# A change to a kernel

A Trainium2 kernel in raw Bass. Each change is traced through the code before it is run; then its result is given, and at the end why.

## The inputs

From the reference program:

~~~python
D_MODEL = 1024
BATCH = 1
SEQ = 1024
DEPTH = 1
POOL_WINDOWS = (2, 4, 8, 16)
POOL_GROUP = D_MODEL // 8
POOL_WIDTH = POOL_GROUP * len(POOL_WINDOWS)
N_HEADS = 8
HEAD_DIM = 64
ATTN_WIDTH = N_HEADS * HEAD_DIM
KV_LATENT = 128
IDX_HEADS = 8
IDX_DIM = 64
TOPK_MAX = 256
Q_BLOCK = 128
D_FF = 4 * D_MODEL
NUM_BUCKETS = 32
MAX_DISTANCE = 128
MAX_EXACT = NUM_BUCKETS // 2
ALPHA = (2 * DEPTH) ** 0.25
BETA = (8 * DEPTH) ** -0.25
LN_EPS = 1e-5
MIX_WIDTH = POOL_WIDTH + ATTN_WIDTH
SPLIT_SIZES = (POOL_WIDTH, ATTN_WIDTH, KV_LATENT, IDX_HEADS * IDX_DIM, IDX_DIM, IDX_HEADS)
D_IN = sum(SPLIT_SIZES)
SPLIT_POINTS = tuple(int(v) for v in np.cumsum(SPLIT_SIZES)[:-1])
kernel_name = "hymba_pool_dsa_deepnorm_trunk"
_drawn_inputs = setup_inputs
def setup_inputs(seed: int = 0) -> dict:
    key = jax.random.key(seed)
    ks = jax.random.split(key, 20)
    def nrm(k, shape, scale):
        return jax.random.normal(k, shape, jnp.float32) * scale
    L = DEPTH
    return {
        "x": nrm(ks[0], (BATCH, SEQ, D_MODEL), 1.0),
        "emb_ln_g": 1.0 + nrm(ks[1], (D_MODEL,), 0.02),
        "emb_ln_b": nrm(ks[2], (D_MODEL,), 0.02),
        "rel_bias": nrm(ks[3], (NUM_BUCKETS, N_HEADS), 0.5),
        "w_in": nrm(ks[4], (L, D_MODEL, D_IN), D_MODEL ** -0.5),
        "pool_w": nrm(ks[5], (L, len(POOL_WINDOWS), POOL_GROUP, POOL_GROUP), POOL_GROUP ** -0.5),
        "pool_scale": 1.0 + nrm(ks[6], (L, POOL_WIDTH), 0.02),
        "kv_norm_g": 1.0 + nrm(ks[7], (L, KV_LATENT), 0.02),
        "w_uk": nrm(ks[8], (L, KV_LATENT, N_HEADS, HEAD_DIM), KV_LATENT ** -0.5),
        "w_uv": nrm(ks[9], (L, KV_LATENT, N_HEADS, HEAD_DIM), KV_LATENT ** -0.5 * BETA),
        "w_o": nrm(ks[10], (L, MIX_WIDTH, D_MODEL), MIX_WIDTH ** -0.5 * BETA),
        "ln1_g": 1.0 + nrm(ks[11], (L, D_MODEL), 0.02),
        "ln1_b": nrm(ks[12], (L, D_MODEL), 0.02),
        "w_up": nrm(ks[13], (L, D_MODEL, D_FF), D_MODEL ** -0.5),
        "w_down": nrm(ks[14], (L, D_FF, D_MODEL), D_FF ** -0.5 * BETA),
        "ln2_g": 1.0 + nrm(ks[15], (L, D_MODEL), 0.02),
        "ln2_b": nrm(ks[16], (L, D_MODEL), 0.02),
    }
def setup_inputs(seed=0):
    import zlib
    import numpy as np
    out = dict(_drawn_inputs(seed))
    spreads = {}
    factors = {'emb_ln_b': 2.691,
     'rel_bias': 6.246,
     'pool_scale': 8.0,
     'kv_norm_g': 8.0,
     'ln1_g': 2.713,
     'ln1_b': 2.799,
     'ln2_g': 2.853,
     'ln2_b': 2.857}
    for name, (base, spread) in spreads.items():
        noise = np.random.default_rng([zlib.crc32(name.encode()), seed]).standard_normal(out[name].shape)
        drawn = base * np.exp(spread * noise) if base else spread * noise
        out[name] = __import__('jax').numpy.asarray(drawn.astype(out[name].dtype))
    for name, factor in factors.items():
        out[name] = (out[name] * factor).astype(out[name].dtype)
    return out
~~~

## The kernel

This version passes the check below. Parts that the changes do not touch are left out, as marked.

~~~python
from contextlib import ExitStack
import numpy as np
import concourse.bass as bass
from concourse import mybir
F32 = mybir.dt.float32
F32R = mybir.dt.float32r
ALU = mybir.AluOpType
ACT = mybir.ActivationFunctionType
P = 128
S = 1024
D = 1024
KT = D // P
CHUNK = 512
CB = CHUNK // P
NB = S // P
HEADS = 8
HD = 64
LAT = 128
WINDOWS = (2, 4, 8, 16)
TOPK = 256
FF = 4 * D
NBUCKET = 32
MAX_DIST = 128
ALPHA = 2.0 ** 0.25
EPS = 1e-5
NEG = -1.0e30
TAKEN = -3.0e38
HIST = 16
NEAR = 2 * P
FWIN = NEAR + P
COL_U, COL_Q, COL_C, COL_IQ = 0, 512, 1024, 1152
COL_IK = COL_IQ + HEADS * HD
COL_IW = COL_IK + HD
KEYW = HD + HEADS
GT = 8
GROUPS = FF // P // GT
GUNITS = 2 * GT
KB = 1024
def bucket_differences():
    n = np.maximum(NEAR - 1 - np.arange(FWIN), 0)
    exact = NBUCKET // 2
    large = exact + (np.log(np.maximum(n, 1) / exact) / np.log(MAX_DIST / exact) * exact).astype(np.int64)
    bucket = np.where(n < exact, n, np.minimum(large, NBUCKET - 1))
    hot = (np.arange(NBUCKET)[:, None] == bucket[None, :]).astype(np.float32)
    hot[NBUCKET - 1] -= 1.0
    return hot
def chunk_uses(c):
    uses = [("ik", c), ("c", c)] + (["wuk", "bias"] if c == 0 else []) + [("iq", c, 0), ("iw", c), ("cR", c)] + [("iq", c, p) for p in (1, 2, 3)] + [("cT", c)]
    return uses + tokens_queries(c)
def tokens_queries(c):
    order = ("u0 u1 u2 po0 u3 po1 q0 po2 q1 po3 q2 q3", "q0 q1 q2 u0 u1 u2 po0 u3 po1 q3 po2 po3")[c]
    return [(name[:-1], c, int(name[-1])) for name in order.split()]
def psum_uses():
    def attention(c):
        out = []
        for step in range(32 * c, 32 * c + 32 + 5):
            out += attention_step(c, step)
        return out
# ... lines 59 to 68 left out
def attention_step(c, step):
    lo, hi = 32 * c, 32 * c + 32
    out = []
    if step % 2 == 1 and lo <= step - 3 < hi:
        out += [("pv", (step - 3) // 2)]
    uv = [("uv", (step - 4) // 2)] if step % 2 == 0 and lo <= step - 4 < hi else []
    transposes = []
    if step < hi:
        i = step // HEADS
        transposes = [("tr", step, t) for t in range((i + 4) // 4)]
    out += uv + transposes if c else transposes + uv
    if step % HEADS == 4 and lo <= step - 12 < hi:
        out += [("aT", (step - 12) // HEADS)]
    return out
LAST_STEP = 32 + 5
def layer(nc, x, emb_ln_g, emb_ln_b, rel_bias, w_in, pool_w, pool_scale, kv_norm_g, w_uk, w_uv, w_o,
          ln1_g, ln1_b, w_up, w_down, ln2_g, ln2_b, buckets, spill, bias_rows, out):
    uses = psum_uses()
    G = {name: k for k, name in enumerate(uses)}
    TR = {name: n + 1 for n, name in enumerate(name for name in uses if name[0] == "tr")}
    EV = {name: sum(1 for n in uses[:k + 1] if n[0] != "proj") for name, k in G.items()}
# ... lines 90 to 96 left out
    with ExitStack() as ctx:
        def sb(name, shape, dt=F32):
            return ctx.enter_context(nc.sbuf_tensor(name, shape, dt))
        def sem(name):
            return ctx.enter_context(nc.semaphore(name))
        g_bank = [ctx.enter_context(nc.psum_tensor(f"g_bank{i}", [P, 512], F32)) for i in range(4)]
        wide = [ctx.enter_context(nc.psum_tensor(f"wide{i}", [P, 1024], F32)) for i in range(2)]
        def bank(name):
            if name[0] == "x1T" and name[2] == 1:
                return g_bank[(G[name] - name[3] + 2 + name[3] % 2) % 4]
            return g_bank[G[name] % 4]
        arena_at = -(-nc.sbuf_base // 32) * 32
        sb("arena", [P, (arena_at - nc.sbuf_base + int(104.25 * KB)) // 4])
        def part(name, kb, shape, dt=F32):
            return nc.alloc_sbuf_tensor_at(name, shape, dt, offset=arena_at + int(kb * KB))
# ... lines 112 to 192 left out
        def pair_slot(tiles, v):
            return tiles[0][:, CB * (v % 2):CB * (v % 2) + CB, :, :] if v < 16 else tiles[v % 2][:, :, :, :]
        def k_columns(w):
            return w[:, :].rearrange("p (k n) -> p k n", k=KT)
        def k_pairs(w):
            return w[:, :].rearrange("p (k n) -> p k n", k=2)
# ... lines 199 to 205 left out
        wdown_in = sem("wdown_in")
        rows_in = sem("rows_in")
        spilled = sem("spilled")
        bias_out = sem("bias_out")
# ... lines 210 to 224 left out
        proj_full = sem("proj_full")
        emb_rows = sem("emb_rows")
        emb_gain_in = sem("emb_gain_in")
        stage_in = sem("stage_in")
# ... lines 229 to 269 left out
        y_added = sem("y_added")
        units = []
        for c in range(2):
            units += [("ik", c), ("c", c)] + [("iq", c, p) for p in range(4)]
            units += [name for name in tokens_queries(c) if name[0] != "po"]
        for c in range(2):
            units += [("wo", c, nh, u) for nh in range(2) for u in range(4)]
            units += [("mlp", c, j) for j in range(GROUPS * GUNITS)]
        U = {name: n for n, name in enumerate(units)}
        dve_lo = [n for n in units if n in (("ik", 0), ("c", 0), ("iq", 0, 0), ("iq", 0, 1), ("iq", 0, 2), ("iq", 0, 3))
                  or n[:2] == ("mlp", 1) or n[:3] == ("wo", 1, 1)]
        pool_lo = [n for n in units if n not in dve_lo]
        LO = {name: (lo_dve, n + 1) for n, name in enumerate(dve_lo)}
        LO.update({name: (lo_pool, n + 1) for n, name in enumerate(pool_lo)})
        def parked(name):
            if name[0] == "wo" and name[2] == 1:
                return wo_hi[name[1]][name[3]], wo_lo[name[1]][name[3]]
            if name[:2] == ("mlp", 1) and name[2] >= GROUPS * GUNITS - 4:
                return end_hi[name[2] % 4], end_lo[name[2] % 4]
            return None
        ringed = [name for name in units if not parked(name)]
        R = {name: n for n, name in enumerate(ringed)}
        def hi_tile(name):
            return parked(name)[0] if parked(name) else whi[R[name] % 2]
        def lo_tile(name):
            return parked(name)[1] if parked(name) else wlo[R[name] % 2]
        def arrivals(n):
            return 16 * (n // 4 + 1)
        def parts_of(name, w):
            return k_columns(w)[:, :, 0:KEYW] if name[0] == "ik" else w[:, :]
        def wait_unit_done(eng, c, g, j, past=0):
            if j < GT:
                eng.wait_ge(g_full, g * GT + (past * GT + EV[("mlp", c, 0)] + j))
                return
            nh, u = divmod(j - GT, 4)
            if u < 3:
                eng.wait_ge(unit_used, g * 6 + (6 * (GROUPS * c + past) + 3 * nh + u + 1))
            else:
                eng.wait_ge(wide_full, g * 8 + (8 * (GROUPS * c + past) + 4 * nh + 4))
        def wait_product(eng, name):
            if name[0] == "mlp":
                wait_unit_done(eng, name[1], name[2] // GUNITS, name[2] % GUNITS)
            elif name[0] != "wo":
                eng.wait_ge(g_full, EV[name])
            elif name[3] == 3:
                eng.wait_ge(proj_full, 8 * name[1] + CB)
            else:
                eng.wait_ge(wo_used, 3 * name[1] + name[3] + 1)
        def split_lo(eng, name, sem_lo, at=None):
            n = U[name]
            eng.wait_ge(hi_ready, n + 1 if at is None else at)
            eng.tensor_tensor(parts_of(name, lo_tile(name)), parts_of(name, wring[n % 4]),
                              parts_of(name, hi_tile(name)).bitcast(F32), ALU.subtract).then_inc(sem_lo, 1)
        EMB0, EMB1, LN1_0, LN1_1, LN2_0, LN2_1 = range(6)
        LN2_UNIT = GT + 1
        LAST_ROWS = [(b, slice(0, D)) for b in range(CB - 1)] + [(CB - 1, slice(0, 512)), (CB - 1, slice(512, D))]
        block = ctx.enter_context(nc.Block())
        @block.sync
        def _(sp):
            def load_unit(name):
                n = U[name]
                slot = wring[n % 4]
                if n >= 4:
                    sp.wait_ge(*LO[units[n - 4]])
                if name[0] == "wo":
                    _, c, nh, u = name
                    sp.dma_start(k_pairs(slot), wod[:, 2 * u:2 * u + 2, nh * 512:nh * 512 + 512]).then_inc(ring_in[n % 4], 16)
# ... lines 337 to 341 left out
            def load_gains(g, b):
                sp.dma_start(gains[:, 0, :], g.to_broadcast([P, D])).then_inc(gains_in, 16)
                sp.dma_start(gains[:, 1, :], b.to_broadcast([P, D])).then_inc(gains_in, 16)
            def load_mlp(c):
                first = U[("mlp", c, 0)]
                sem_lo, lo_base = LO[("mlp", c, 0)]
                sp.wait_ge(*LO[units[first - 1]])
                for g in range(GROUPS):
                    for j in range(GUNITS):
                        load_mlp_unit(c, g, j)
                        if c == 1:
                            if (g, j) == (0, 6):
                                sp.wait_ge(x1_rows, 2 * CB)
                                load_gains(ln2_g, ln2_b)
                            if j == 8 and g:
                                store(g - 1)
                            continue
                        if (g, j) == (0, 8):
                            sp.wait_ge(proj_full, 2 * CB)
                            sp.wait_ge(relu_ready, 48)
                            sp.dma_start(emb_rows_g[:, 0, :], emb_ln_g.rearrange("(o d) -> o d", o=1).to_broadcast([P, D])).then_inc(emb_gain_in, 16)
                            sp.dma_start(emb_rows_g[:, 1, :], emb_ln_b.rearrange("(o d) -> o d", o=1).to_broadcast([P, D])).then_inc(emb_gain_in, 16)
                        if j == 8:
                            load_stage(g)
                        if j == 4 and g:
                            store_stage(g - 1)
                if c:
                    store(CB - 1)
                    return
                store_stage(CB - 1)
            def load_stage(b):
                sp.wait_ge(spilled, 16 * (NB + max(b - 1, 0)))
                sp.dma_start(emb_stage[:, b % 2, :], spilld[CB + b]).then_inc(stage_in, 16)
            def store_stage(b):
                sp.wait_ge(emb_rows, CB + b + 1)
                sp.dma_start(spilld[CB + b], emb_stage[:, b % 2, :]).then_inc(spilled, 16)
            def load_mlp_unit(c, g, j):
                first = U[("mlp", c, 0)]
                sem_lo, lo_base = LO[("mlp", c, 0)]
# ... lines 381 to 390 left out
            def store(b):
                sp.wait_ge(out_rows, b + 1)
                sp.dma_start(outd[b], rows[:, b, :]).then_inc(stored, 16)
            def load_units(names):
                for name in names:
                    load_unit(name)
            for b in range(CB):
                sp.dma_start(rows[:, b, :], xd[b]).then_inc(x_in[b], 16)
            sp.dma_start(vec_rows[0:8, :], emb_ln_g.rearrange("(k p) -> k p", p=P)).then_inc(small_in, 16)
            sp.dma_start(vec_rows[8:16, :], emb_ln_b.rearrange("(k p) -> k p", p=P)).then_inc(small_in, 16)
            sp.dma_start(vec_rows[16:20, :], pool_scale.rearrange("o (k p) -> (o k) p", p=P)).then_inc(small_in, 16)
            sp.dma_start(vec_rows[20:21, :], kv_norm_g).then_inc(small_in, 16)
            load_unit(units[0])
            load_unit(units[1])
            load_unit(units[2])
            load_unit(units[3])
            sp.dma_start(wuk_raw[:, :], w_uk.rearrange("o c h d -> (o c) (h d)")).then_inc(late_in, 16)
            sp.dma_start(relb[:, :], rel_bias).then_inc(late_in, 16)
            sp.dma_start(hots[:, :], buckets).then_inc(late_in, 16)
            sp.dma_start(wuv[:, :], w_uv.rearrange("o c h d -> (o c) (h d)")).then_inc(late_in, 16)
            sp.dma_start(poolw[:, :, :], pool_w.rearrange("o g c d -> c (o g) d")).then_inc(late_in, 16)
            load_gains(emb_ln_g.rearrange("(o d) -> o d", o=1), emb_ln_b.rearrange("(o d) -> o d", o=1))
            load_units(units[4:7])
            for b in range(CB):
                sp.wait_ge(xhat_ready, b + 1)
                sp.dma_start(spilld[b], rows[:, b, :]).then_inc(spilled, 16)
            sp.wait_ge(spilled, 16 * CB)
            sp.wait_ge(g_full, EV[("xT", 0, KT - 1)])
            for b in range(CB):
                sp.dma_start(rows[:, b, :], xd[CB + b]).then_inc(x_in[CB + b], 16)
            sp.wait_ge(bias_row_ready, 1)
            sp.dma_start(bias_rows, bias_row[:, :]).then_inc(bias_out, 16)
            sp.wait_ge(bias_out, 16)
            sp.dma_start(near_up[:, :, :], bass.AP(tensor=bias_rows.tensor, offset=0, ap=[[1, P], [FWIN, HEADS], [1, NEAR]])
                         ).then_inc(bias_in, 16)
            load_units(units[7:U[("iq", 1, 3)]])
            for b in range(CB):
                sp.wait_ge(xhat_ready, CB + b + 1)
                sp.dma_start(spilld[CB + b], rows[:, b, :]).then_inc(spilled, 16)
            sp.wait_ge(spilled, 16 * NB)
            sp.wait_ge(g_full, EV[("xT", 1, KT - 1)])
            for b in range(CB):
                sp.dma_start(rows[:, b, :], spilld[b]).then_inc(rows_in, 16)
            load_units(units[U[("iq", 1, 3)]:U[("wo", 0, 1, 0)]])
            sp.wait_ge(emb_rows, CB)
            load_gains(ln1_g, ln1_b)
            load_units(units[U[("wo", 0, 1, 0)]:U[("mlp", 0, 0)]])
            load_mlp(0)
            load_units(units[U[("wo", 1, 0, 0)]:U[("wo", 1, 1, 0)]])
            sp.wait_ge(spilled, 16 * (NB + CB))
            sp.wait_ge(masked, 64)
            for b in range(CB):
                sp.dma_start(score[:, b, :], spilld[CB + b]).then_inc(rows_in, 16)
            load_units(units[U[("wo", 1, 1, 0)]:U[("mlp", 1, 0)]])
            load_mlp(1)
            for n, (b, at) in enumerate(LAST_ROWS):
                sp.wait_ge(out_rows, CB + n + 1)
                sp.dma_start(outd[CB + b][:, at], score[:, b, at]).then_inc(stored, 16)
            sp.wait_ge(stored, 16 * (NB + 1))
        def pooling(eng, c, link):
            for g, w in enumerate(WINDOWS):
                u = uT[:, g % 2, :]
                eng.wait_ge(g_evac, EV[("u", c, g)])
                link(eng.tensor_copy(u[:, 0:HIST], hist[:, g, :]))
                src, reach = u, 1
                while reach < w:
                    dst = win[:, (reach.bit_length() - 1) % 2, :]
                    link(eng.tensor_tensor(dst[:, reach:HIST + CHUNK], src[:, reach:HIST + CHUNK],
                                           src[:, 0:HIST + CHUNK - reach], ALU.add))
                    src, low, reach = dst, reach, 2 * reach
                    if reach < w:
                        link(eng.tensor_copy(dst[:, 0:low], u[:, 0:low]))
                done = pooledT[:, g % 2, :]
                if g >= 2:
                    eng.wait_ge(g_full, EV[("po", c, g - 2)])
                if c == 0:
                    link(eng.tensor_tensor(done[:, 0:w - 1], src[:, HIST:HIST + w - 1], recip_count[:, 0:w - 1], ALU.mult))
                    link(eng.tensor_copy(hist[:, g, :], u[:, CHUNK:CHUNK + HIST]))
                    link(eng.tensor_tensor(done[:, 0:w - 1], done[:, 0:w - 1], u[:, HIST:HIST + w - 1], ALU.subtract))
                at = w - 1 if c == 0 else 0
                eng.scalar_tensor_tensor(out=done[:, at:CHUNK], in0=src[:, HIST + at:HIST + CHUNK], scalar=1.0 / w,
                                         in1=u[:, HIST + at:HIST + CHUNK], op0=ALU.mult, op1=ALU.subtract)\
                    .then_inc(pooled_ready, 1)
                yield g
        def x_lo(eng, what, c, sem_lo, affine=None):
            for k in range(KT):
                if affine and k % 2:
                    gain, bias = affine
                    eng.wait_ge(g_evac, EV[(what, c, k)])
                    eng.tensor_scalar(val[:, k % 2, :], bank((what, c, k))[:, :], gain[:, k:k + 1], bias[:, k:k + 1],
                                      ALU.mult, ALU.add).then_inc(val_ready, 1)
                    eng.wait_ge(val_ready, (0 if what == "xT" else 4 + 4 * c) + k // 2 + 1)
                eng.wait_ge(g_evac, EV[(what, c, k)])
                eng.tensor_tensor(xlo[:, k, :], val[:, k % 2, :], xhi[:, k, :].bitcast(F32), ALU.subtract).then_inc(sem_lo, 1)
        def projection_steps():
            return [(0, u, b) for u in range(4) for b in range(CB)] + [(1, u, b) for b in range(CB) for u in range(4)]
        def dot_of(n):
            return (n // HEADS + 2, n % HEADS) if n < 16 else ((n - 16) % CB + CB, (n - 16) // CB)
        def dots_after(c, nh, u, b):
            return [16 + 4 * u + b] if c == 0 and nh == 0 else []
        def rows_of(c):
            return score if c else rows
        def mlp_dots(j):
            return (range(32, 34), range(34, 36), range(36, 42), range(42, 48))[j] if j < 4 else ()
        def x1_at(tile, half, kp):
            return tile[:, 2 * kp:2 * kp + 2, half * 2 * P:half * 2 * P + 2 * P]
        def x1_bank(name):
            return bank(name)[:, :].rearrange("p (k t) -> p k t", k=2)
        def x1_lo(eng, c, half, pieces):
            for kp in pieces:
                name = ("x1T", c, half, kp)
                eng.wait_ge(g_evac, EV[name])
                eng.tensor_tensor(x1_at(xlo, half, kp), x1_bank(name), x1_at(xhi, half, kp).bitcast(F32), ALU.subtract)\
                    .then_inc(x_lo_dve, 1)
        def keys_queries_lo(eng, c, link, between=None):
            eng.wait_ge(g_evac, EV[("ik", c)])
            at = slice(c * CHUNK, (c + 1) * CHUNK)
# ... lines 508 to 510 left out
            for p in range(4):
# ... lines 512 to 521 left out
                if p == 2:
# ... lines 523 to 525 left out
                    eng.wait_ge(lat_lo_ready, c + 1)
        def mlp_lo(eng, c, g, last, before=None):
            sem_lo = LO[("mlp", c, 0)][0]
            for j in range(GUNITS):
# ... lines 530 to 532 left out
                    split_lo(eng, ("mlp", c, g * GUNITS + j + 2), sem_lo)
                elif not last:
                    split_lo(eng, ("mlp", c, (j + 2) % GUNITS), sem_lo, g * GUNITS + (U[("mlp", c, 0)] + j + 3))
# ... lines 536 to 540 left out
        def _(pool):
# ... lines 542 to 563 left out
            def link(ins):
                steps[0] += 1
                ins.then_inc(pool_steps, 1)
                pool.wait_ge(pool_steps, steps[0])
            def inverse_std(l, blocks=range(CB)):
                eps = EPS / ALPHA ** 2 if l in (LN2_0, LN2_1) else EPS
                for b in blocks:
                    n = 4 * l + b
                    pool.wait_ge(stats_ready, n + 1)
                    pool.tensor_scalar(rstd[:, n:n + 1], mean_var[:, n, 1:2], eps, None, ALU.add).then_inc(var_eps, 1)
                    pool.wait_ge(var_eps, n + 1)
                    pool.tensor_tensor(rstd[:, n:n + 1], rstd[:, n:n + 1], power[:, :], ALU.pow).then_inc(rstd_ready, 1)
            def latents_inverse_rms(c):
                at = slice(CB * c, CB * c + CB)
                pool.wait_ge(csum_ready, CB * c + CB)
                link(pool.tensor_scalar(crstd[:, at], csum[:, at], 1.0 / LAT, EPS, ALU.mult, ALU.add))
                pool.tensor_tensor(crstd[:, at], crstd[:, at], power[:, :].to_broadcast([P, CB]), ALU.pow)\
                    .then_inc(crstd_ready, 1)
            def diagonals(blocks):
                for i in blocks:
                    pool.wait_ge(score_added, 8 * (i - 2) + 8 if i < CB else 48)
                    diag = score[:, i % CB, i * P:(i + 1) * P]
                    pool.affine_select(out=diag, in_=diag, compare_op=ALU.is_ge, fill=TAKEN, base=0,
                                       pattern=[[-1, P]], channel_multiplier=1).then_inc(diag_masked, 1)
            def head_masks(c):
                pool.wait_ge(g_full, EV[("po", 1, 3)])
                for m in range(32 * c, 32 * c + 32):
                    i, h = divmod(m, HEADS)
                    length = (i + 1) * P
                    near = min(NEAR, length)
                    if h == 0 and i >= 2:
                        pool.wait_ge(mask_ready, i - 1)
                    if m >= 2:
                        pool.wait_ge(masked, m - 1)
                    if h < 2 and length > NEAR:
                        pool.tensor_copy(mask[:, m % 2, 0:length - NEAR], score[:, i % CB, 0:length - NEAR])
                    pool.tensor_tensor(mask[:, m % 2, length - near:length], score[:, i % CB, length - near:length],
                                       near_bias[:, h, NEAR - near:NEAR], ALU.add).then_inc(mask_full, 1)
            def emb_gains():
                pool.wait_ge(gains_in, 32)
                for b in range(CB):
                    pool.wait_ge(rows_in, 16 * (b + 1))
                    link(pool.tensor_tensor(rows[:, b, :], rows[:, b, :], gains[:, 0, :], ALU.mult))
                    yield b
                    pool.tensor_tensor(rows[:, b, :], rows[:, b, :], gains[:, 1, :], ALU.add).then_inc(emb_rows, 1)
                    yield b
            def staged_gains(b):
                pool.wait_ge(emb_gain_in, 32)
                pool.wait_ge(stage_in, 16 * (b + 1))
                row = emb_stage[:, b % 2, :]
                link(pool.tensor_tensor(row, row, emb_rows_g[:, 0, :], ALU.mult))
                pool.tensor_tensor(row, row, emb_rows_g[:, 1, :], ALU.add).then_inc(emb_rows, 1)
            def add_y(c, g, nh):
                pool.wait_ge(g_full, EV[("x1T", c, 1, KT // 2 - 1)])
                for b in range(CB):
                    pool.wait_ge(y_evac, g * 8 + (8 * GROUPS * c + 4 * nh + b + 1 + CB))
                    piece = rows_of(c)[:, b, nh * 512:nh * 512 + 512]
                    pool.tensor_tensor(piece, piece, y_stage[:, b, :], ALU.add).then_inc(y_added, 1)
            def lo(*names):
                for name in names:
                    split_lo(pool, name, lo_pool)
            inverse_std(EMB0)
            latents_inverse_rms(0)
            lo(*units[U[("u", 0, 0)]:U[("q", 0, 2)]])
            inverse_std(EMB1, [0])
            lo(("q", 0, 2))
            inverse_std(EMB1, [1])
            lo(("q", 0, 3))
            inverse_std(EMB1, [2, 3])
            diagonals((2, 3))
            lo(("ik", 1), ("c", 1))
            x_lo(pool, "xT", 1, x_lo_pool)
            lo(("iq", 1, 0), ("iq", 1, 1))
            def ahead(p):
                if p == 1:
                    latents_inverse_rms(1)
                unit = units[U[("iq", 1, p)] + 2]
                lo(unit)
                pool.wait_ge(*LO[unit])
            pool.wait_ge(*LO[("iq", 1, 1)])
            keys_queries_lo(pool, 1, link, ahead)
            gained = emb_gains()
            for name in units[U[("iq", 1, 3)] + 3:U[("wo", 0, 0, 2)]]:
                lo(name)
                next(gained)
            head_masks(0)
            lo(*units[U[("wo", 0, 0, 2)]:U[("mlp", 0, 0)]])
            lo(("mlp", 0, 0), ("mlp", 0, 1))
            inverse_std(LN1_0)
            def add_at(c, g):
                def before(j):
                    if j in (GT + 3, GT + 7):
                        add_y(c, g, (j - GT) // 4)
                    if j == GT + 5:
                        staged_gains(g)
                return before
            def first_group(j):
                if j == 4:
                    diagonals((4, 5, 6, 7))
                add_at(0, 0)(j)
            for g in range(GROUPS):
                mlp_lo(pool, 0, g, g == GROUPS - 1, first_group if g == 0 else add_at(0, g))
            lo(("wo", 1, 0, 0), ("wo", 1, 0, 1))
            head_masks(1)
            lo(("wo", 1, 0, 2), ("wo", 1, 0, 3))
            inverse_std(LN1_1)
            for g in range(GROUPS):
                inverse_std(LN2_0, [g])
                if g < GROUPS - 1:
                    add_y(1, g, 0)
                    add_y(1, g, 1)
            inverse_std(LN2_1)
        @block.vector
        def _(dve):
            n_steps = [0]
            def chain(ins):
                n_steps[0] += 1
                ins.then_inc(dve_steps, 1)
                dve.wait_ge(dve_steps, n_steps[0])
            def statistics(l, b):
                nc.vector.bn_stats(stats[:, b, 0:6], rows[:, b, 0:512])
                chain(nc.vector.bn_stats(stats[:, b, 6:12], rows[:, b, 512:1024]))
                nc.vector.bn_aggr(mean_var[:, 4 * l + b, :], stats[:, b, :]).then_inc(stats_ready, 1)
            def normalize(l, c):
                for b in range(CB + 1):
                    if b < CB:
                        dve.wait_ge(x_in[CB * c + b], 16)
                        statistics(l, b)
                    if b > 0:
                        n = 4 * l + b - 1
                        dve.wait_ge(rstd_ready, n + 1)
                        nc.vector.tensor_scalar(rows[:, b - 1, :], rows[:, b - 1, :], mean_var[:, n, 0:1], rstd[:, n:n + 1],
                                                ALU.subtract, ALU.mult).then_inc(xhat_ready, 1)
                    yield b
            def out_norm_first(c, l, b, at=slice(0, D)):
                dve.wait_ge(gains_in, 32 * 3)
                dve.wait_ge(stats_ready, 4 * l + b + 1)
                y = rows_of(c)[:, b, at]
                chain(nc.vector.scalar_tensor_tensor(out=y, in0=y, scalar=mean_var[:, 4 * l + b, 0:1], in1=gains[:, 0, at],
                                                     op0=ALU.subtract, op1=ALU.mult))
            def out_norm_second(c, l, b, at=slice(0, D)):
                n = 4 * l + b
                y = rows_of(c)[:, b, at]
                dve.wait_ge(rstd_ready, n + 1)
                nc.vector.scalar_tensor_tensor(out=y, in0=y, scalar=rstd[:, n:n + 1], in1=gains[:, 1, at],
                                               op0=ALU.mult, op1=ALU.add).then_inc(out_rows, 1)
            def add_score(n):
# ... lines 711 to 716 left out
                if h == 0:
                    nc.vector.tensor_scalar(s, relu_sb[:, n % 2, 0:length], idx_w[:, i, h:h + 1], None, ALU.mult)\
                        .then_inc(score_added, 1)
                else:
# ... lines 721 to 724 left out
            PAIR_STEPS = 2 + 4 * (P // 8) + 2 * (TOPK // 8 - P // 8)
            def mask_of(i, w):
                s = score[:, i % CB, 0:(i + 1) * P]
                chain(nc.vector.tensor_tensor(s, w, s, ALU.is_equal))
                nc.vector.tensor_scalar(s, s, NEG, None, ALU.mult).then_inc(mask_ready, 1)
            def select_pair():
                w = [work[:, 0:3 * P], work[:, 3 * P:7 * P]]
                drop, rounds = P // 8, TOPK // 8
                dve.wait_ge(diag_masked, 2)
                nc.vector.tensor_scalar(w[0], score[:, 2, 3 * P - 1::-1], -1.0, None, ALU.mult).then_inc(topk_steps, 1)
                nc.vector.tensor_copy(w[1], score[:, 3, 0:4 * P]).then_inc(topk_steps, 1)
                with dve.Fori(0, drop) as r:
# ... lines 737 to 773 left out
            def mask_logits(m):
                i, h = divmod(m, HEADS)
                length = (i + 1) * P
                dve.wait_ge(logits_full, m + 1)
                dve.wait_ge(mask_full, m + 1)
                if m >= 2:
                    i2 = (m - 2) // HEADS
                    dve.wait_ge(g_full, EV[("tr", m - 2, (i2 + 4) // 4 - 1)])
                nc.vector.tensor_tensor_reduce(logit[:, m % 2, 0:length], wide[m % 2][:, 0:length],
                                               mask[:, m % 2, 0:length], -1.0, -TAKEN, ALU.add, ALU.min,
                                               neg_max[:, m % 2:m % 2 + 1]).then_inc(masked, 1)
            def probabilities_lo(m):
                i = m // HEADS
                for t in range((i + 4) // 4):
                    name = ("tr", m, t)
                    n = min(4, i + 1 - 4 * t)
                    at = slice(4 * t, 4 * t + n)
                    dve.wait_ge(g_evac, EV[name])
                    nc.vector.tensor_tensor(pair_slot(probs_lo, m // 2)[:, at, m % 2, :],
                                            bank(name)[:, 0:n * P].rearrange("p (k q) -> p k q", k=n),
                                            pair_slot(probs_hi, m // 2)[:, at, m % 2, :].bitcast(F32),
                                            ALU.subtract).then_inc(probs_lo_ready, 1)
            def latent_parts_lo():
                dve.wait_ge(latT_hi_ready, 1)
                nc.vector.tensor_tensor(latT_lo[:, :], latT[:, :], latT_hi[:, :].bitcast(F32), ALU.subtract)\
                    .then_inc(latT_lo_ready, 1)
                for h in range(HEADS):
                    name = ("ql", 1, h)
                    dve.wait_ge(g_evac, EV[name])
                    nc.vector.scalar_tensor_tensor(out=qlat_lo[:, h, :], in0=bank(name)[:, :], scalar=HD ** -0.5,
                                                   in1=qlat_hi[:, h, :].bitcast(F32), op0=ALU.mult, op1=ALU.subtract)\
                        .then_inc(qlat_lo_ready, 1)
            def scale_heads(i):
                dve.wait_ge(exp_ready, 8 * i + 8)
                chain(nc.vector.reciprocal(exp_rec[:, i % 2, :], exp_sum[:, i % 2, :]))
                dve.wait_ge(g_evac, EV[("uv", 4 * i + 3)])
                a = att[:, i % 2, :].rearrange("p (h d) -> p h d", h=HEADS)
                nc.vector.tensor_tensor(a, a, exp_rec[:, i % 2, :].unsqueeze(2).to_broadcast([P, HEADS, HD]), ALU.mult)\
                    .then_inc(att_ready, 1)
            def attention(c):
                for step in range(32 * c, 32 * c + 32 + 5):
                    if step < 32 * c + 32:
                        mask_logits(step)
                    if 32 * c + 2 <= step < 32 * c + 34:
                        probabilities_lo(step - 2)
                    if step % HEADS == 3 and step - 11 >= 32 * c:
                        scale_heads((step - 11) // HEADS)
                    if step == 32 * c + 34:
                        mix_lo(c, 0)
            def mix_lo(c, n):
                raw, hi_part, lo_part = ((pool_out[c], pool_hi, pool_lo_part), (att_outT, att_hi, att_lo))[n]
                for k in range(4):
                    dve.wait_ge(mix_hi_ready, 8 * c + 4 * n + k + 1)
                    nc.vector.tensor_tensor(lo_part[:, k, :], raw[:, k, :], hi_part[:, k, :].bitcast(F32), ALU.subtract)\
                        .then_inc(mix_lo_ready, 1)
            def x1_norm(c, l, b):
                n = 4 * l + b
                y = rows_of(c)[:, b, :]
                dve.wait_ge(gains_in, 32 * 2)
                dve.wait_ge(stats_ready, n + 1)
                chain(nc.vector.scalar_tensor_tensor(out=y, in0=y, scalar=mean_var[:, n, 0:1], in1=gains[:, 0, :],
                                                     op0=ALU.subtract, op1=ALU.mult))
                dve.wait_ge(rstd_ready, n + 1)
                nc.vector.scalar_tensor_tensor(out=y, in0=y, scalar=rstd[:, n:n + 1], in1=gains[:, 1, :],
                                               op0=ALU.mult, op1=ALU.add).then_inc(x1_rows, 1)
            def add_residual(c, l):
                dve.wait_ge(rows_in, 16 * CB * (c + 1))
                dve.wait_ge(emb_rows, CB * (c + 1))
                for nh, u, b in projection_steps():
                    n = 8 * c + 4 * nh + b
                    if u == 3:
                        dve.wait_ge(proj_full, n + 1)
                        piece = rows_of(c)[:, b, nh * 512:nh * 512 + 512]
                        nc.vector.scalar_tensor_tensor(out=piece, in0=piece, scalar=ALPHA, in1=bank(("proj", c, nh, b))[:, :],
                                                       op0=ALU.mult, op1=ALU.add).then_inc(wo_added, 1)
                        dve.wait_ge(wo_added, n + 1)
                        nc.vector.bn_stats(stats[:, b, 6 * nh:6 * nh + 6], piece).then_inc(bn_ready, 1)
                        if nh == 1:
                            dve.wait_ge(bn_ready, n + 1)
                            nc.vector.bn_aggr(mean_var[:, 4 * l + b, :], stats[:, b, :]).then_inc(stats_ready, 1)
                            x1_norm(c, l, b)
                            if b == CB - 2:
                                x1_lo(dve, c, 0, range(3))
                    if c and (nh, u, b) == (0, 2, CB - 1):
                        for piece in range(4):
                            split_lo(dve, ("wo", 1, 1, piece), lo_dve)
                    if c and (nh, u, b) in ((0, 3, CB - 1), (1, 0, 0)):
                        split_lo(dve, ("mlp", 1, nh), lo_dve)
                    for d in dots_after(c, nh, u, b):
                        add_score(d)
                x1_lo(dve, c, 0, [3])
                x1_lo(dve, c, 1, range(4))
            def last_products():
                for b in range(CB):
                    dve.wait_ge(y_added, CB + 16 * GROUPS - 8)
                    dve.wait_ge(wide_full, 16 * GROUPS - 8 + b + 1)
                    add_last(0, b)
                    half_statistics(0, b)
                for b in range(CB):
                    dve.wait_ge(wide_full, 16 * GROUPS - 4 + b + 1)
                    add_last(1, b)
                    half_statistics(1, b)
                    nc.vector.bn_aggr(mean_var[:, 4 * LN2_1 + b, :], stats[:, b, :]).then_inc(stats_ready, 1)
                    out_norm_first(1, LN2_1, b)
                    for block, at in LAST_ROWS:
                        if block == b:
                            out_norm_second(1, LN2_1, b, at)
            def half_statistics(nh, b):
                dve.wait_ge(y_evac, CB + 16 * GROUPS - 8 + 4 * nh + b + 1)
                chain(nc.vector.bn_stats(stats[:, b, 6 * nh:6 * nh + 6], score[:, b, nh * 512:nh * 512 + 512]))
            def add_last(nh, b):
                piece = score[:, b, nh * 512:nh * 512 + 512]
                nc.vector.scalar_tensor_tensor(out=piece, in0=wide[b // 2][:, (b % 2) * 512:(b % 2) * 512 + 512],
                                               scalar=1.0 / ALPHA, in1=piece, op0=ALU.mult, op1=ALU.add).then_inc(y_evac, 1)
# ... lines 888 to 895 left out
            split_lo(dve, ("iq", 0, 0), lo_dve)
            keys_queries_lo(dve, 0, chain, lambda p: split_lo(dve, dve_lo[3 + p], lo_dve) if p < 3 else None)
            pooled = pooling(dve, 0, chain)
            normalized = normalize(EMB1, 1)
            for n in range(8):
                if n < 4:
                    next(pooled)
                add_score(2 * n)
                add_score(2 * n + 1)
                if n >= 3:
                    next(normalized)
            select_pair()
            for g in pooling(dve, 1, chain):
# ... lines 909 to 921 left out
            def first_norm(b):
                def before(j):
                    if j == LN2_UNIT:
                        dve.wait_ge(y_added, CB + 8 * GROUPS)
                        statistics(LN2_0, b)
                    elif j == LN2_UNIT + 1:
                        out_norm_first(0, LN2_0, b)
                    elif j == LN2_UNIT + 2:
                        out_norm_second(0, LN2_0, b)
                return before
# ... lines 932 to 935 left out
        def _(act):
            def full(name):
                act.wait_ge(g_full, EV[name])
            def copy_out(name, out_ap, in_ap, func=ACT.Copy, **kw):
                full(name)
                nc.scalar.activation(out_ap, in_ap, func, **kw).then_inc(g_evac, 1)
            def transposed(c, what, g, b, sem_lo, lo_before):
                for k in range(KT):
                    name = (what, c, k)
                    full(name)
                    if k >= 2:
                        act.wait_ge(sem_lo, lo_before + k - 1)
                    elif c == 1:
                        act.wait_ge(iq_lo_ready, 4)
                    affine = dict(scale=g[:, k:k + 1], bias=b[:, k:k + 1])
                    if k % 2 == 0 or (what, c) == ("xT", 1):
                        nc.scalar.activation(val[:, k % 2, :], bank(name)[:, :], ACT.Identity, **affine)
                    nc.scalar.activation(xhi[:, k, :], bank(name)[:, :], ACT.Identity, **affine).then_inc(g_evac, 1)
            def hi(name):
                n = U[name]
                act.wait_ge(ring_in[n % 4], arrivals(n))
                if name[0] == "wo" and parked(name):
                    if name[1] == 0:
                        act.wait_ge(mix_lo_ready, 8)
                    act.wait_ge(logits_full, 32 * name[1] + 32)
                elif parked(name):
                    act.wait_ge(g_full, EV[("mlp", 1, GROUPS * GT - 1)])
                elif R[name] >= 2:
                    wait_product(act, ringed[R[name] - 2])
                nc.scalar.activation(parts_of(name, hi_tile(name)), parts_of(name, wring[n % 4]), ACT.Copy).then_inc(hi_ready, 1)
            def hi_after(name):
                hi(units[U[name] + 2])
            def keys_queries(c):
                hi_after(("ik", c))
# ... lines 970 to 1015 left out
            def relu_dots(n):
                i = dot_of(n)[0]
                act.wait_ge(dots_full, n + 1)
                if n >= 2:
                    act.wait_ge(score_added, n - 1)
                nc.scalar.activation(relu_sb[:, n % 2, 0:(i + 1) * P], wide[n % 2][:, 0:(i + 1) * P], ACT.Relu)\
                    .then_inc(relu_ready, 1)
# ... lines 1023 to 1040 left out
            def latent_queries(c):
                for h in range(HEADS):
                    copy_out(("ql", c, h), (qlat_hi if c else qlatT)[:, h, :], bank(("ql", c, h))[:, :], scale=HD ** -0.5)
            def exps(m):
                i, h = divmod(m, HEADS)
                act.wait_ge(masked, m + 1)
                p = logit[:, m % 2, 0:(i + 1) * P]
                nc.scalar.activation(p, p, ACT.Exp, scale=-1.0, bias=neg_max[:, m % 2:m % 2 + 1],
                                     accum_out=exp_sum[:, i % 2, h:h + 1]).then_inc(exp_ready, 1)
            def attention(c):
                lo, hi = 32 * c, 32 * c + 32
                exps(lo)
                for step in range(lo, lo + LAST_STEP):
                    if step + 1 < hi:
                        exps(step + 1)
# ... lines 1056 to 1076 left out
            def mix_hi(c, n):
                raw, part = ((pool_out[c], pool_hi), (att_outT, att_hi))[n]
                act.wait_ge(masked, 32 * c + 32)
                act.wait_ge(g_evac, EV[("aT", CB * c + CB - 1) if n else ("tr", 32 * c + 31, c)])
                for k in range(4):
                    nc.scalar.activation(part[:, k, :], raw[:, k, :], ACT.Copy).then_inc(mix_hi_ready, 1)
            def x1_hi(c, half, pieces):
                for kp in pieces:
                    name = ("x1T", c, half, kp)
                    full(name)
                    nc.scalar.activation(x1_at(xhi, half, kp), x1_bank(name), ACT.Copy).then_inc(g_evac, 1)
            def output_projection(c):
                mix_hi(c, 1)
                next_hi = {(0, 0, 3): [("wo", c, 0, 2)], (0, 1, 3): [("wo", c, 0, 3), ("wo", c, 1, 0)],
                           (0, 2, 1): [("wo", c, 1, 1)], (0, 2, 3): [("wo", c, 1, 2)], (0, 3, 1): [("wo", c, 1, 3)],
                           (0, 3, 3): [("mlp", c, 0)], (1, 0, 0): [("mlp", c, 1)]}
                for nh, u, b in projection_steps():
                    for name in next_hi.get((nh, u, b), []):
                        hi(name)
                    for d in dots_after(c, nh, u, b):
                        relu_dots(d)
                x1_hi(c, 0, range(4))
                x1_hi(c, 1, range(4))
            def mlp(c, g, last, past=0, dotted=False):
                base, evacs, first = G[("mlp", c, 0)], EV[("mlp", c, 0)] + GT * past, U[("mlp", c, 0)] + GUNITS * past
                for j in range(GUNITS):
# ... lines 1103 to 1124 left out
                    else:
                        hi(("wo", 1, 0, j - GUNITS + 2))
                    if j < GT:
                        act.wait_ge(h_lo_ready[c], g * GT + (past * GT + j + 1))
# ... lines 1129 to 1132 left out
            def mlp_groups(c):
                if c == 0:
                    mlp(0, 0, False, dotted=True)
                with act.Fori(0, GROUPS - 2 + c) as g:
                    mlp(c, g, False, 1 - c)
                mlp(c, GROUPS - 1, True)
            act.sem_inc(y_evac, CB)
            copy_out("vecs", vecs[:, :], bank("vecs")[:, 0:21])
            act.wait_ge(g_evac, EV["vecs"])
            hi(units[0])
            transposed(0, "xT", emb_g, emb_b, x_lo_dve, 0)
            hi(units[1])
            keys_queries(0)
            products(0)
# ... lines 1147 to 1165 left out
        def _(pe):
# ... lines 1167 to 1184 left out
            def transposes(name, parts):
                free(name)
                ps = bank(name)
                for n, part in enumerate(parts):
                    rows_in_part = part.shape[0]
                    last = nc.tensor.transpose(ps[:, n * P:n * P + rows_in_part] if rows_in_part == P
                                               else ps[:, 0:rows_in_part], part,
                                               ident[0:rows_in_part, 0:rows_in_part])
                last.then_inc(g_full, 1)
            def keep_warm(n):
                for _ in range(n):
                    nc.tensor.transpose(wide[0][:, 0:P], ident[:, :], ident[:, :])
            def evacuated(name):
                pe.wait_ge(g_evac, EV[name])
            def x_transposes(c, what):
                pe.wait_ge(xhat_ready, CB * c + CB)
                for k in range(KT):
                    transposes((what, c, k), [rows[:, b, k * P:(k + 1) * P] for b in range(CB)])
            def x1_transposes(c, half, pieces):
                pe.wait_ge(x1_rows, CB * c + 2 * half + 2)
                for kp in pieces:
                    transposes(("x1T", c, half, kp), [rows_of(c)[:, 2 * half + b, k * P:(k + 1) * P]
                                                      for k in (2 * kp, 2 * kp + 1) for b in range(2)])
            def x1_ready(c, half, kp):
                pe.wait_ge(x_lo_dve, KT * (1 + c) + 4 * half + kp + 1)
            def x_ready(what, c, k):
                if what == "x1T":
                    x1_ready(c, 1, k // 2)
                elif c == 1:
                    pe.wait_ge(x_lo_pool, k + 1)
                else:
                    pe.wait_ge(x_lo_dve, k + 1)
            def three_passes(out_ap, w_hi, w_lo, m_hi, m_lo, first, last):
                nc.tensor.matmul(out_ap, w_hi, m_hi, start=first, stop=False)
                nc.tensor.matmul(out_ap, w_hi, m_lo, start=False, stop=False)
                return nc.tensor.matmul(out_ap, w_lo, m_hi, start=False, stop=last)
            def column_products(out_ap, slot, x_parts=None, dots=()):
                h, l = k_columns(whi[slot]), k_columns(wlo[slot])
                m = out_ap.shape[0]
                for k in range(KT):
                    if dots and k >= 2:
                        dot(dots[k - 2])
                    if x_parts:
                        x_ready(*x_parts, k)
                    ins = three_passes(out_ap, h[:, k, 0:m], l[:, k, 0:m], xhi[:, k, :], xlo[:, k, :], k == 0, k == KT - 1)
                return ins
            def project(name, x_parts=None):
                pe.wait_ge(*LO[name])
                free(name)
                m = KEYW if name[0] == "ik" else P
                column_products(bank(name)[0:m, :], R[name] % 2, x_parts).then_inc(g_full, 1)
# ... lines 1236 to 1255 left out
            def latent_transposes(c):
                pe.wait_ge(lat_ready, CB * (c + 1))
                transposes(("cT", c), [lat_val[:, b, :] for b in range(CB)])
# ... lines 1259 to 1272 left out
            def latent_queries(c):
                evacuated(("q", c, 3))
                for h in range(HEADS):
                    name = ("ql", c, h)
                    free(name)
                    half = slice((h % 2) * HD, (h % 2) * HD + HD)
                    nc.tensor.matmul(bank(name)[:, :], wukT[half, h // 2, :], qT[half, h // 2, :],
                                     start=True, stop=True).then_inc(g_full, 1)
# ... lines 1281 to 1310 left out
            def attention(c):
                lo, hi = 32 * c, 32 * c + 32
                evacuated(("ql", c, 7))
                pe.wait_ge(relu_ready, 16 if c == 0 else 48)
                if c:
                    pe.wait_ge(latT_lo_ready, 1)
                    pe.wait_ge(qlat_lo_ready, HEADS)
                logits(lo)
                logits(lo + 1)
                for step in range(lo, lo + LAST_STEP):
                    if step + 2 < hi:
                        logits(step + 2)
# ... lines 1323 to 1353 left out
            def output_projection(c):
                pe.wait_ge(masked, 32 * c + 32)
                for nh, u, b in projection_steps():
                    name = ("wo", c, nh, u)
                    if b == 0:
                        pe.wait_ge(*LO[name])
# ... lines 1360 to 1400 left out
            def down_products(c, g, nh, b, u, slot_hi, slot_lo):
                h, l = k_pairs(slot_hi), k_pairs(slot_lo)
                acc = wide[b // 2][:, (b % 2) * 512:(b % 2) * 512 + 512]
                at = slice(b * P, b * P + P)
                for k in range(2):
                    f = 2 * u + k
                    last = three_passes(acc, hhi[:, f, at], hlo[:, f, at], h[:, k, :], l[:, k, :], f == 0, f == GT - 1)
                return last
            def mlp(c, g, last_group, past=0, first=False):
                dotted = first and c == 0
                base, evacs = G[("mlp", c, 0)], EV[("mlp", c, 0)] + GT * past
                sem_lo, lo_base = LO[("mlp", c, 0)]
# ... lines 1413 to 1416 left out
                for j in range(2 if first else 0, GUNITS - 4 if last_group else GUNITS):
                    pe.wait_ge(sem_lo, g * GUNITS + (lo_base + j))
                    slot = (split + j) % 2
                    if j < GT:
                        pe.wait_ge(g_evac, g * GT + (evacs + j - 4))
                        dots = mlp_dots(j) if dotted else ()
                        column_products(g_bank[(base + j) % 4][:, :], slot, None, dots).then_inc(g_full, 1)
                        continue
                    nh, u = divmod(j - GT, 4)
# ... lines 1426 to 1445 left out
            def mlp_groups(c):
                pe.wait_ge(masked, 32 * c + 32)
                mlp(c, 0, False, first=True)
                with pe.Fori(0, GROUPS - 1 - c) as g:
                    mlp(c, g, False, 1)
                if c:
                    mlp(c, GROUPS - 1, True)
# ... lines 1453 to 1474 left out
_INS = ["x", "emb_ln_g", "emb_ln_b", "rel_bias", "w_in", "pool_w", "pool_scale", "kv_norm_g", "w_uk", "w_uv", "w_o",
        "ln1_g", "ln1_b", "w_up", "w_down", "ln2_g", "ln2_b"]
def kernel(**inputs):
# ... lines 1478 to 1481 left out
    for name in _INS:
        a = np.ascontiguousarray(inputs[name])
        arrays[f"in_{name}"] = a
        args.append(nc.dram_tensor(f"in_{name}", a.shape, mybir.dt.from_np(a.dtype), kind="ExternalInput").ap())
    arrays["in_buckets"] = bucket_differences()
    args.append(nc.dram_tensor("in_buckets", (NBUCKET, FWIN), F32, kind="ExternalInput").ap())
    args.append(nc.dram_tensor("normalized_rows", (S, D), F32).ap())
    args.append(nc.dram_tensor("bias_rows", (HEADS, FWIN), F32).ap())
    args.append(nc.dram_tensor("out_0", (1, S, D), F32, kind="ExternalOutput").ap())
# ... lines 1491 to 1494 left out
~~~

## The check

Each version is built for the chip and then run in the instruction-level simulator with its race detector on. The run must end, and the outputs must be finite and agree with the reference within bounds. A version can fail by a data race, a semaphore race, a deadlock, NaN or inf, wrong values, a read of memory that it has not written, or a refusal by the build. The simulator fills memory that was never written with NaN and refuses most reads of bytes that still belong to an earlier tile.

## Change 1, to the kernel above

~~~diff
--- before.py
+++ after.py
@@ -432,9 +432,10 @@
             for b in range(CB):
                 sp.dma_start(rows[:, b, :], spilld[b]).then_inc(rows_in, 16)
             load_units(units[U[("iq", 1, 3)]:U[("wo", 0, 1, 0)]])
+            load_units(units[U[("wo", 0, 1, 0)]:U[("wo", 0, 1, 1)]])
             sp.wait_ge(emb_rows, CB)
             load_gains(ln1_g, ln1_b)
-            load_units(units[U[("wo", 0, 1, 0)]:U[("mlp", 0, 0)]])
+            load_units(units[U[("wo", 0, 1, 1)]:U[("mlp", 0, 0)]])
             load_mlp(0)
             load_units(units[U[("wo", 1, 0, 0)]:U[("wo", 1, 1, 0)]])
             sp.wait_ge(spilled, 16 * (NB + CB))
@@ -645,9 +646,13 @@
             gained = emb_gains()
             for name in units[U[("iq", 1, 3)] + 3:U[("wo", 0, 0, 2)]]:
                 lo(name)
-                next(gained)
+                if name[0] == "u" and name[2] < 2 or name[0] == "q" and name[2] == 2:
+                    next(gained)
             head_masks(0)
-            lo(*units[U[("wo", 0, 0, 2)]:U[("mlp", 0, 0)]])
+            for name in units[U[("wo", 0, 0, 2)]:U[("mlp", 0, 0)]]:
+                lo(name)
+                for _ in range(2):
+                    next(gained, None)
             lo(("mlp", 0, 0), ("mlp", 0, 1))
             inverse_std(LN1_0)
             def add_at(c, g):
@@ -837,11 +842,11 @@
                 nc.vector.scalar_tensor_tensor(out=y, in0=y, scalar=rstd[:, n:n + 1], in1=gains[:, 1, :],
                                                op0=ALU.mult, op1=ALU.add).then_inc(x1_rows, 1)
             def add_residual(c, l):
-                dve.wait_ge(rows_in, 16 * CB * (c + 1))
-                dve.wait_ge(emb_rows, CB * (c + 1))
                 for nh, u, b in projection_steps():
                     n = 8 * c + 4 * nh + b
                     if u == 3:
+                        dve.wait_ge(rows_in, 16 * CB * (c + 1))
+                        dve.wait_ge(emb_rows, CB * c + (b + 1 if c == 0 else CB))
                         dve.wait_ge(proj_full, n + 1)
                         piece = rows_of(c)[:, b, nh * 512:nh * 512 + 512]
                         nc.vector.scalar_tensor_tensor(out=piece, in0=piece, scalar=ALPHA, in1=bank(("proj", c, nh, b))[:, :],
~~~

### Trace

1. The diff, in order.
 - SP: `load_unit` of ("wo",0,1,0) moves ahead of `sp.wait_ge(emb_rows, CB)` and `load_gains(ln1_g, ln1_b)`. It touches `wring`, `ring_in` and `gains`.
 - Pool, first loop: `next(gained)` runs only for u0, u1 and q2. It touches `rows`, `gains`, `pool_steps` and `emb_rows`.
 - Pool, after `head_masks(0)`: the wo/lo splits become a loop with two `next(gained, None)` after each.
 - DVE: the `rows_in` and `emb_rows` waits in `add_residual` move under `u == 3`. The `emb_rows` threshold is b+1 for c=0 and 8 for c=1.

2. Unit numbers. Chunk 0 has ik 0, c 1, iq 2-5, u0-u3 6-9 and q0-q3 10-13. Chunk 1 has ik 14, c 15, iq 16-19, q0 20, q1 21, q2 22, u0-u3 23-26 and q3 27. The wo(0,0,u) units are 28-31, wo(0,1,u) are 32-35, and mlp 0 starts at 36. The SP slices are 19:32, then 32:33, then 33:36, so every unit is loaded once and in order.

3. Does the early load of unit 32 overwrite a live slot? It uses `wring[0]` and, by `sp.wait_ge(*LO[units[n - 4]])`, waits for the lo of unit 28. That split reads the slot after `hi_ready` 29, so both readers of unit 28 are finished. The `emb_rows` wait was not what guarded this slot. Part of `load_unit` is left out, but the wo branch is printed.

4. Does the generator run to its end? It yields eight times: multiply and add for four blocks. The first loop covers units 22-29.
 - It advances at q2 (b0 multiply), u0 (b0 add, `emb_rows` 1) and u1 (b1 multiply).
 - After `head_masks(0)`, unit 30 gives b1 add (`emb_rows` 2) and b2 multiply.
 - Unit 31 gives b2 add (3) and b3 multiply.
 - Unit 32 gives b3 add (4), then exhaustion, which the default `None` absorbs. Units 33-35 add nothing.
 The total is 4, as SP and DVE need. Later `staged_gains` counts go on from 4, matching `CB + b + 1` in `store_stage`.

5. Is the multiply-to-add dependence kept across `head_masks(0)`? `link` increments `pool_steps` and waits at once, with the count taken when the instruction is emitted, so the generator's laziness cannot skew it. The b1 multiply has landed before the masks start. The Trainium skill's GPSIMD page warns only about partitions that another core wrote; here the wait is present anyway.

6. Is `gains` still the embedding pair when Pool reads it late? SP replaces it only after `emb_rows` reaches 4, which is the b3 add. That is the last Pool read of `gains` in the generator, and the increment rides on its completion. The wait `gains_in` 32 was taken at the first `next`, and no second load can precede 4. DVE's x1_norm waits for `gains_in` 64, which needs both ln1 transfers complete. That order holds.

7. Could the deferral close a cycle? SP stops at `emb_rows` 4 with unit 32 already issued. Pool reaches 4 after the lo of unit 32, which needs `hi_ready` 33.
 - ACT issues hi of unit 30 at (0,0,3), and of units 31 and 32 at (0,1,3).
 - Unit 30 waits for `wo_used` 1 and unit 31 for 2, both from PE passes over units 28 and 29, whose lo parts precede `head_masks(0)`.
 - Unit 32 is parked and waits for `mix_lo_ready` 8 and `logits_full` 32, plus `ring_in[0]` at arrivals(32)=144, which SP's load supplies.
 None of these needs unit 33 or later. Had the load stayed behind the wait, Pool and SP would have stopped each other; the first hunk prevents that.

8. ACT also runs relu_dots(16) to (22) before its (0,1,3) hi calls. relu_dots(18) waits for `score_added` 17, and relu_dots(22) for 21. DVE gives these in `add_score` at u=0 and u=1. With the old opening wait for `emb_rows` 4, DVE would have sat before dot 16 while Pool needed unit 30's hi. The moved wait avoids this: at u below 3, chunk 0 waits on no residual row. The body of `add_score` is partly left out, but its position is plain.

9. DVE at nh=0, u=3. Block 0 needs `emb_rows` 1, already given. Block 1 needs 2 (after the lo of unit 30), block 2 needs 3 (after 31), and block 3 needs 4 (after 32). PE's passes for nh=0 use units 28-31 only. ACT's hi of unit 33 at (0,2,1) waits for SP, which is released by the b3 add; that add needs nothing DVE does at u=3. For nh=1 the threshold is already satisfied. PE bank release through `free` is left out, but DVE's evacuation of the nh=0 banks depends only on the chain above.

10. Does DVE touch a row Pool still changes? The first residual write of block b waits for b+1. Pool's increments come in block order from its adds, and the PSUM page of the Trainium skill gives GpSimd's queue as strict FIFO. Thus the value b+1 means the add of block b is complete. Pool may then be working on block b+1, which is a different slice of `rows`. `bn_stats` and x1_norm come later still. SP's loads into `rows` are also ordered, by `rows_in` 64 before the first piece.

11. Does early DVE work for chunk 0 overwrite `score` that `head_masks(0)` reads? DVE itself waited for `mask_full` 32 in `mask_logits(31)`, so all Pool masks were complete before `add_residual`. The deleted wait on `emb_rows` was met before the masks in the old order, so it never protected them.

12. Chunk 1. The threshold is `CB * 1 + CB` = 8 and `rows_in` is 128, as formerly, but now at the first u=3. Earlier DVE work is only the split of wo(1,1,0..3) at (0,2,3), since the mlp split follows (0,3,3). Could those splits land in the staging buffer, whose placement is left out? Each waits for `hi_ready`, whose ACT copy waits for `ring_in` of a unit SP loads after `spilled` 16*(NB+CB). This orders them behind the staged rows. `score` and the parked wo tiles are live together, so the in-flight `score` loads cannot be their target. The first DVE read of `score` in this function is at u=3, under both waits.

13. Counts of `lo_pool` are unchanged, because Pool still splits units 30 to 35 in list order before mlp 0. No shape, tile or operand is new, so legality and space do not move.

14. Weighing. The riskiest points are the SP-Pool-ACT loop around unit 32 and DVE's per-block start on `rows`. The first is closed by the load moved above `sp.wait_ge(emb_rows, CB)`, the second by `emb_rows` b+1. The remaining doubt lies in arena aliases and left-out PE lines. The forecast is that the version passes.

Verdict before the run: it passes the check (chance of passing: 90 in 100).

### Result

The version passed the check. It also gave the right result on a Trainium2 chip.

## Why change 1 passed

A near version deadlocked:

~~~text
DeadlockException: Deadlock detected!
simulate(): machine quiescent with 53 timeline(s) still parked — deadlock:
  core 0 I-1919: parked on SemWait { wait: SyncWait { sync_type: semaphore, id: 135, ant_name: Some("emb_rows"), wait_mode: sem_ge_imm, wait_value: Some(4), wait_reg: None }, receive_overhead_ns: 11 }
  core 0 I-229: parked on SemWait { wait: SyncWait { sync_type: semaphore, id: 135, ant_name: Some("emb_rows"), wait_mode: sem_ge_imm, wait_value: Some(4), wait_reg: None }, receive_overhead_ns: 0 }
[cut]
~~~

From that version to this one:

~~~diff
--- before.py
+++ after.py
@@ -433,7 +433,8 @@
                 sp.dma_start(rows[:, b, :], spilld[b]).then_inc(rows_in, 16)
             load_units(units[U[("iq", 1, 3)]:U[("wo", 0, 1, 0)]])
+            load_units(units[U[("wo", 0, 1, 0)]:U[("wo", 0, 1, 1)]])
             sp.wait_ge(emb_rows, CB)
             load_gains(ln1_g, ln1_b)
-            load_units(units[U[("wo", 0, 1, 0)]:U[("mlp", 0, 0)]])
+            load_units(units[U[("wo", 0, 1, 1)]:U[("mlp", 0, 0)]])
             load_mlp(0)
             load_units(units[U[("wo", 1, 0, 0)]:U[("wo", 1, 1, 0)]])
@@ -646,5 +647,5 @@
             for name in units[U[("iq", 1, 3)] + 3:U[("wo", 0, 0, 2)]]:
                 lo(name)
-                if name[0] == "q" or name[2] < 2:
+                if name[0] == "u" and name[2] < 2 or name[0] == "q" and name[2] == 2:
                     next(gained)
             head_masks(0)
@@ -842,9 +843,9 @@
                                                op0=ALU.mult, op1=ALU.add).then_inc(x1_rows, 1)
             def add_residual(c, l):
-                dve.wait_ge(rows_in, 16 * CB * (c + 1))
-                dve.wait_ge(emb_rows, CB * (c + 1))
                 for nh, u, b in projection_steps():
                     n = 8 * c + 4 * nh + b
                     if u == 3:
+                        dve.wait_ge(rows_in, 16 * CB * (c + 1))
+                        dve.wait_ge(emb_rows, CB * c + (b + 1 if c == 0 else CB))
                         dve.wait_ge(proj_full, n + 1)
                         piece = rows_of(c)[:, b, nh * 512:nh * 512 + 512]
~~~

The rule comes from the code: the increment that makes `emb_rows` reach 4 must not need an engine that is itself waiting for 4. Before the change Pool gave all four before `head_masks(0)`.

In the near version Pool's first loop advances the generator six times (q2, u0, u1, q3 and two wo units), so `emb_rows` stands at 3. The last add follows the split of ("wo",0,0,2), which needs ACT's `hi` at (0,0,3). Before that, `relu_dots(18)` waits for `score_added` 17, which is `add_score(16)`. DVE was still at the opening `dve.wait_ge(emb_rows, CB * (c + 1))`, a wait for 4: a ring DVE, Pool, ACT, DVE. The message shows two waiters at 4, I-1919 and I-229, likely DVE and SP; it does not name engines. In that version SP is a bystander, since unit 30 is already loaded.

The passing version waits only at `u == 3`, so the dots at u 0 to 2 run. Its last add moves behind the split of ("wo",0,1,0), so that unit's load must precede SP's `sp.wait_ge(emb_rows, CB)`; the added `load_units` line does this. Leaving out only that line would close a Pool, ACT and SP ring (not run). Per-block `b + 1` keeps DVE off a row before its gain add is complete.

The trace in hindsight. The forecast was right. Step 8 decided it: it found that the opening wait would hold DVE before dot 16 while Pool needed unit 30's `hi`, which is the near version's ring. Steps 4, 7 and 9 complete it: 3 + 2 + 2 + 1 generator yields, arrivals 144, and thresholds 1 to 4 met after units 23, 30, 31 and 32. Steps 9 and 12 rested partly on left-out lines (`free`, the PE passes, tile placement); the pass shows no fault there in the simulator, and the chip run gave the right result.

To carry over. When work that feeds a semaphore is deferred behind later splits, follow each waiter for its final value and check that none of them, while parked, withholds something those splits need, including an early wait on an engine that also feeds another one.
